# A change to a kernel

A Trainium2 kernel in raw Bass. Each change is traced through the code before it is run; then its result is given, and at the end why.

## The inputs

From the reference program:

~~~python
D_MODEL = 1024
BATCH = 1
SEQ = 512
DEPTH = 1
DEC_BATCH = 1
DEC_SEQ = 512
PAST_LEN = 128
RET_HEADS = 4
RET_DK = 128
RET_DV = 256
RET_CHUNK = 128
ATT_GROUPS = ((128, 1), (512, 4), (2048, 16))
ATT_HEADS_PER_GROUP = 8
ATT_HEADS = ATT_HEADS_PER_GROUP * len(ATT_GROUPS)
ATT_DH = 64
N_EXPERTS = 16
EC_CAPACITY_FACTOR = 2
EXPERT_HIDDEN = 2048
ROPE_THETA = 10000.0
EPS = 1e-6
N_BRANCHES = 2
RQ = RET_HEADS * RET_DK
RV = RET_HEADS * RET_DV
AQ = ATT_HEADS * ATT_DH
A_OUT = ATT_HEADS_PER_GROUP * ATT_DH
IN_COLS = 2 * RQ + 2 * RV + 3 * AQ + N_BRANCHES * D_MODEL
kernel_name = "hybrid_retention_dilated_attn_ec_moe_encoder"
_drawn_inputs = setup_inputs
def setup_inputs(seed: int = 0) -> dict:
    key = jax.random.key(seed)
    ks = jax.random.split(key, 20)
    f32 = jnp.float32
    def nrm(k, shape, scale):
        return jax.random.normal(k, shape, f32) * scale
    base_decay = jnp.log(1.0 - 2.0 ** (-5.0 - jnp.arange(RET_HEADS, dtype=f32)))
    return {
        "x_prompt": nrm(ks[0], (BATCH, SEQ, D_MODEL), 1.0),
        "x_sample": nrm(ks[1], (DEC_BATCH, DEC_SEQ, D_MODEL), 1.0),
        "norm_mix": 1.0 + nrm(ks[2], (DEPTH, D_MODEL), 0.02),
        "w_in": nrm(ks[3], (DEPTH, D_MODEL, IN_COLS), D_MODEL ** -0.5),
        "ret_log_decay_fwd": base_decay[None] * jnp.exp(nrm(ks[4], (DEPTH, RET_HEADS), 0.1)),
        "ret_log_decay_bwd": base_decay[None] * jnp.exp(nrm(ks[5], (DEPTH, RET_HEADS), 0.1)),
        "ret_norm": 1.0 + nrm(ks[6], (DEPTH, RV), 0.02),
        "w_ret_out": nrm(ks[7], (DEPTH, RV, D_MODEL), RV ** -0.5),
        "w_att_out": nrm(ks[8], (DEPTH, A_OUT, D_MODEL), A_OUT ** -0.5),
        "w_out": nrm(ks[9], (DEPTH, D_MODEL, D_MODEL), D_MODEL ** -0.5),
        "norm_ffn": 1.0 + nrm(ks[10], (DEPTH, D_MODEL), 0.02),
        "w_router": nrm(ks[11], (DEPTH, D_MODEL, N_EXPERTS), D_MODEL ** -0.5),
        "w_exp_gate": nrm(ks[12], (DEPTH, N_EXPERTS, D_MODEL, EXPERT_HIDDEN), D_MODEL ** -0.5),
        "w_exp_up": nrm(ks[13], (DEPTH, N_EXPERTS, D_MODEL, EXPERT_HIDDEN), D_MODEL ** -0.5),
        "w_exp_down": nrm(ks[14], (DEPTH, N_EXPERTS, EXPERT_HIDDEN, D_MODEL), EXPERT_HIDDEN ** -0.5),
        "norm_final": 1.0 + nrm(ks[15], (D_MODEL,), 0.02),
    }
def setup_inputs(seed=0):
    import zlib
    import numpy as np
    out = dict(_drawn_inputs(seed))
    spreads = {}
    factors = {'norm_mix': 3.18, 'ret_norm': 4.974, 'norm_ffn': 3.349, 'norm_final': 2.857}
    for name, (base, spread) in spreads.items():
        noise = np.random.default_rng([zlib.crc32(name.encode()), seed]).standard_normal(out[name].shape)
        drawn = base * np.exp(spread * noise) if base else spread * noise
        out[name] = __import__('jax').numpy.asarray(drawn.astype(out[name].dtype))
    for name, factor in factors.items():
        out[name] = (out[name] * factor).astype(out[name].dtype)
    return out
~~~

## The kernel

This version passes the check below. Parts that the changes do not touch are left out, as marked.

~~~python
from contextlib import ExitStack, contextmanager
import numpy as np
import concourse.bass as bass
from concourse import mybir
F32 = mybir.dt.float32
F32R = mybir.dt.float32r
BF16 = mybir.dt.bfloat16
F16 = mybir.dt.float16
U32 = mybir.dt.uint32
ALU = mybir.AluOpType
ACT = mybir.ActivationFunctionType
AXX = mybir.AxisListType.X
P = 128
D = 1024
KC = D // P
T = 512
NB = 2
NT = T // P
RH, RDK, RDV = 4, 128, 256
NG, HG, DH = 3, 8, 64
# ... lines 21 to 23 left out
RES = 4
WIN0 = 64
BLOCK = P // RES
# ... lines 27 to 34 left out
PIECES = ((0, 3), (3, 6), (6, 8))
HALVES = ((0, 4), (4, 8))
# ... lines 37 to 45 left out
OPENING = ((0, 2), (2, 5), (5, 8))
BEGUN = 5
NORM2_PLACE = (0, 3, 1, 2)
WARM_START, WARM_FIRST, WARM_GATHER, WARM_SPLIT, WARM_NORM = 3, 1, 6, 2, 4
WARM_ROUNDS = {1: 1, 2: 1, 3: 1, 4: 1, 5: 1, 6: 1, 7: 1}
MK = 2
MN = 1024
# ... lines 53 to 56 left out
START = 1
# ... lines 58 to 60 left out
    def n(self, more=0):
        return self.items + (self.k + more)
# ... lines 63 to 84 left out
def head_schedule():
# ... lines 86 to 88 left out
    for word in order.split():
# ... lines 90 to 92 left out
        kind, u, i = tiles.pop(0)
# ... lines 94 to 123 left out
def opening_schedule(follows):
    if not follows:
        first = [("Z", WARM_START), ("X", 0), ("F", 0), ("H", 0), ("Z", WARM_FIRST), ("F", 1), ("Q", 2, 0),
# ... lines 127 to 130 left out
    first = [("H", 0), ("Y", 3), ("L", 1), ("Q", 2, 0), ("M", 3), ("H", 1), ("P", 2, 0), ("W", 0), ("N", 2),
# ... lines 132 to 156 left out
def hybrid_encoder(nc, x, w_a, w_b, w_c, w_ca, w_d, w_router, gain_c, gain_rows, decays, norm_final,
# ... lines 158 to 160 left out
    with ctx:
        base = 16512
        cursor = [base]
        def put(name, shape, dt, at=None):
# ... lines 165 to 238 left out
        rot = [put(f"rot{i}", [P, T], F32)[0] for i in range(2)]
        crossed = [put(f"crossed{i}", [P, T], F32)[0] for i in range(2)]
# ... lines 241 to 325 left out
        bank = [ctx.enter_context(nc.psum_tensor(f"bank{i}", [P, 2, 512], F32)) for i in range(4)]
        ps_proj, ps_tr, ps_sc, ps_out = bank
        logits = [a[:, k, 0:NE] for a in (ps_sc, ps_out) for k in range(2)]
        ps_g, ps_t, ps_u, ps_d = bank
        def sem(name):
            return ctx.enter_context(nc.semaphore(name))
# ... lines 332 to 341 left out
        s_proj = sem("tile_projected")
        s_pair_hi = sem("first_group_rotated_hi")
        s_pair_lo = sem("first_group_rotated_lo")
        s_turned_hi = sem("retention_rotated_hi")
        s_turned_lo = sem("retention_rotated_lo")
        s_first_half = sem("values_and_gates_half_projected")
        s_proj_free = [sem(f"projection_read{i}") for i in range(2)]
# ... lines 349 to 363 left out
        s_vlo = sem("retention_values_rests")
        s_xms = sem("token_mean_square_ready")
        s_xstd = sem("token_deviation_ready")
        s_ms = sem("mean_square_ready")
        s_bias = sem("half_mean_square_scaled")
        s_std = sem("deviation_ready")
# ... lines 370 to 375 stand in the diff
        s_decay = sem("decays_ready")
        s_swish = sem("retention_gate_ready")
        s_rvar = sem("retention_inverse_variance")
        s_rrstd = sem("retention_rstd")
        s_rn = sem("retention_normalised")
        s_sm = sem("masked_scores")
        s_same = sem("row_matching_ready")
# ... lines 383 to 428 left out
        s_stored = [sem(f"result_stored{i}") for i in range(2)]
        s_row = sem("last_rows_summed")
        s_rowsq = sem("last_rows_mean_square")
        s_rowvar = sem("last_rows_inverse_variance")
        s_rowrstd = sem("last_rows_rstd")
# ... lines 434 to 441 stand in the diff
        def apart(eng, spacer):
            eng.sem_inc(spacer, 1)
        def mixer_tallies():
            return {"w": Tally(2), "proj": Tally(2), "tr": Tally(2), "sc": Tally(2), "out": Tally(2),
                    "turn": Tally(2), "ret": Tally(), "score": Tally(2),
                    "step": Tally(2), "mix": Tally(), "hi": Tally(), "lo": Tally(),
                    "link": Tally(), "piece": Tally(), "half": Tally(), "first": Tally(), "pair": Tally(), "turned": Tally(),
                    "cut": Tally(), "swap": Tally(), "raw0": Tally(), "raw1": Tally()}
        def some(*names):
            return {k: v for k, v in mixer_tallies().items() if k in names}
# ... lines 452 to 456 left out
        def natural(i):
            return slice(i * P, (i + 1) * P)
        def head_rows(a):
            return slice(DH * a, DH * (a + 1))
# ... lines 461 to 463 left out
        def tile_read(eng, proj):
            eng.wait_ge(s_proj_free[proj.slot], START + proj.lap + 1)
# ... lines 466 to 486 left out
        def kept_rows(r):
            row = RES * P
# ... lines 489 to 491 left out
        def _(sp):
            t = some("w", "proj", "out", "swap")
            w = t["w"]
            def load_unit(src, size):
                sp.wait_ge(s_wlo[w.slot], START + w.lap)
                sp.dma_start(w_raw[w.slot][:, 0:size], src).then_inc(s_wraw[w.slot], 16)
                w.k += 1
            def shift_values():
# ... lines 500 to 504 left out
                sp.wait_ge(s_kept, t["swap"].n() * 16 + 16)
# ... lines 506 to 532 left out
            def load_first_unit(part):
                if part == 0:
                    sp.wait_ge(s_wlo[w.slot], START + w.lap)
                lo, hi = OPENING[part]
# ... lines 537 to 546 left out
            for b in range(NB):
# ... lines 548 to 557 left out
                if b == 0:
                    for dst, src in ((mask0[:, :], mask0_c),
                                     (mask12[:, :], mask12_c), (dist[:, :], dist_c), (gain[:, :], gain_c),
                                     (decay_all[:, :, :], decays), (router[:, :, :], w_router)):
                        sp.dma_start(dst, src).then_inc(s_tables, 16)
                load_pair(0, 1)
                sp.wait_ge(s_proj, START + b * PER_BATCH["proj"])
# ... lines 565 to 580 left out
                sp.wait_ge(s_proj, done + GATES_DONE)
# ... lines 582 to 584 left out
                sp.wait_ge(s_proj, done + ATT_OUT_DONE)
# ... lines 586 to 591 left out
                if b < NB - 1:
                    sp.wait_ge(s_proj, done + COLUMNS_DONE)
                    apart(sp, s_apart_sp)
                    load_tokens(b + 1, range(NT))
            sp.wait_ge(s_proj, START + NB * PER_BATCH["proj"])
# ... lines 597 to 612 left out
            def load_down(e, f):
                for j in range(4):
                    row = MN * f + MK * P * j
# ... lines 616 to 636 left out
        @block.gpsimd
        def _(pool):
            for each in primed:
                pool.sem_inc(each, START)
            t = some("turn", "proj", "w", "piece")
            turn, proj, w, piece = t["turn"], t["proj"], t["w"], t["piece"]
# ... lines 643 to 649 stand in the diff
                proj.k += 1
            def split_piece(size, part):
                lo, hi = PIECES[part]
                cols = slice(size // 8 * lo, size // 8 * hi)
                piece.k += 1
                pool.wait_ge(s_whi, piece.n())
                apart(pool, s_apart_pool)
                ins = pool.tensor_tensor(w_lo[w.slot][:, cols], w_raw[w.slot][:, cols],
                                         w_hi[w.slot][:, cols].bitcast(F32), ALU.subtract)
                if hi == 8:
                    ins.then_inc(s_wlo[w.slot], 1)
                    w.k += 1
            def run(schedule, sizes=None, opening=0):
                sizes = list(sizes) if sizes else None
                for what, *arg in schedule:
# ... lines 665 to 668 left out
                    if what == "W" and sizes is None:
# ... lines 670 to 769 left out
        def _(pe):
            t = some("w", "proj", "tr", "sc", "out", "turn", "ret", "step", "half", "turned", "pair", "cut", "swap")
            w, proj, tr, sc, outs = t["w"], t["proj"], t["tr"], t["sc"], t["out"]
            def project_values(part, i):
# ... lines 774 to 776 left out
                if part == 0 and i < 2:
                    pe.wait_ge(s_proj_free[tile.slot], START + tile.lap)
# ... lines 779 to 786 left out
                if part == 1:
                    last.then_inc(s_proj, 1)
# ... lines 789 to 791 left out
            def project(tokens, opening=None, begin=0, end=None):
                wh, wl = (by_group(a[w.slot][:, :]) for a in (w_hi, w_lo))
                if begin == 0:
                    pe.wait_ge(s_proj_free[proj.slot], START + proj.lap)
# ... lines 796 to 804 left out
                if end is None:
                    last.then_inc(s_proj, 1)
                    proj.k += 1
            def project_pair(wh, wl):
                pe.wait_ge(s_proj_free[proj.slot], START + proj.lap)
# ... lines 810 to 813 left out
                last.then_inc(s_proj, 1)
                proj.k += 1
                t["turn"].k += 1
            def project_out(half, i, mixed):
                pe.wait_ge(s_proj_free[proj.slot], START + proj.lap)
# ... lines 819 to 830 left out
                last.then_inc(s_proj, 1)
                proj.k += 1
            def project_turned(chunks, hi, lo, cc, ready=None, halves=False, begin=0, end=None, later=0):
# ... lines 834 to 838 left out
                if begin == 0:
                    pe.wait_ge(s_proj_free[tile.slot], START + tile.lap)
# ... lines 841 to 851 left out
                if end is None:
                    last.then_inc(s_proj, 1)
# ... lines 854 to 865 left out
            def attention_step(what, arg):
# ... lines 867 to 869 left out
                elif what == "S":
                    i = arg[0]
                    if i == 0:
                        pe.wait_ge(s_pair_lo, t["pair"].n())
                        pe.wait_ge(s_rope, scored[0])
# ... lines 875 to 887 left out
                elif what == "I":
                    pe.wait_ge(s_same, 1)
                    all_read(pe, s_sc_free, sc)
                    pe.wait_ge(s_spread, t["swap"].n(1))
# ... lines 892 to 904 left out
                elif what == "V":
                    all_read(pe, s_tr_free, tr)
                    all_read(pe, s_out_free, outs)
                    pe.wait_ge(s_shifted, t["swap"].n() * 16 * RES)
# ... lines 909 to 922 left out
            def retention_step(what, arg, split):
                ret, cut = t["ret"], t["cut"]
                if what == "K":
                    j = arg[0]
                    pe.wait_ge(s_turned_lo, t["turned"].n())
                    pe.wait_ge(s_sc_free[sc.slot], START + sc.lap)
# ... lines 929 to 933 left out
                elif what == "O":
                    i = arg[0]
                    if i == 0:
                        all_read(pe, s_sc_free, sc)
                        pe.wait_ge(s_swish, ret.n(1))
# ... lines 939 to 951 left out
                elif what == "A":
                    c = arg[0]
                    pe.wait_ge(s_rn, ret.n(1))
# ... lines 955 to 961 left out
            turned, operand, begun, scored = {}, {}, {}, [0]
# ... lines 963 to 1179 left out
            keep_busy(WARM_SPLIT, ps_proj[:, 0, :])
            operand_ready(1)
            gate_cols(True)
            up_cols()
            with rolled(pe, NE - 1, mt, {"unit": 24, "slot": 24, "tr": 6, "step": 2}) as e:
                expert(e, False)
# ... lines 1186 to 1195 stand in the diff
                act.wait_ge(s_wraw[w.slot], 16 * raw.n())
            def split_unit(size, part=None):
                lo, hi = (0, 8) if part is None else part if part in HALVES else PIECES[part]
                cols = slice(size // 8 * lo, size // 8 * hi)
                if lo == 0:
                    loaded(NG if size == KC * NBC else 1)
                act.wait_ge(s_proj, START + began[0])
                act.activation(w_hi[w.slot][:, cols], w_raw[w.slot][:, cols], ACT.Copy)\
                    .then_inc(s_whi, 1)
                if hi == 8:
                    w.k += 1
            def split_out(n):
                loaded(1)
                act.wait_ge(s_proj, START + began[0])
                act.activation(out_hi[n], shaped(w_raw[w.slot], n), ACT.Copy).then_inc(s_whi, 1)
                w.k += 1
            def operand_hi(dst, src, scale=1.0):
                act.activation(dst, src, ACT.Copy, scale=scale).then_inc(s_hi, 1)
                t["hi"].k += 1
            def projected(dst, src):
                act.wait_ge(s_proj, START + proj.n(1))
# ... lines 1217 to 1229 stand in the diff
            def stored(b, norms, mixed):
                for i in norms:
                    act.wait_ge(s_store_n[i], 16 * b)
                if mixed:
                    for each in s_store_x:
                        act.wait_ge(each, 16 * b)
            def attention_step(what, arg, opening=0):
                score = t["score"]
                if what == "R":
                    u, i = arg
                    slot, count = spun.pop((u, i))
                    src = rot[slot][:, :]
# ... lines 1242 to 1255 stand in the diff
                    sc.k += 2
                    act.wait_ge(s_sm, START + score.n(1))
                    for side, scores in enumerate((near, wide)):
                        for a in range(2):
                            last = act.activation(scores[:, i, a, :], scores[:, i, a, :], ACT.Exp,
                                                  bias=stats[:, 0, 0, side, i, a:a + 1], scale=DH ** -0.5,
                                                  accum_out=stats[:, 0, 1, side, i, a:a + 1])
                    last.then_inc(s_exp, 1)
                    score.k += 1
                elif what == "I":
                    t["swap"].k += 1
                    act.wait_ge(s_gap, t["swap"].n())
                    act.activation(share[:, :, :], gap[:, :, :], ACT.Exp).then_inc(s_share, 1)
                elif what == "T":
                    act.wait_ge(s_tr, tr.n(1))
                    act.activation(near[:, arg[0], :, :], ps_tr[:, tr.slot, :].rearrange("p (a n) -> p a n", a=2),
                                   ACT.Copy).then_inc(s_tr_free[tr.slot], 1)
# ... lines 1273 to 1277 left out
            def retention_step(what, arg):
                ret = t["ret"]
                if what == "G":
                    act.wait_ge(s_dexp, ret.n(1))
# ... lines 1282 to 1286 left out
                elif what == "O":
                    i = arg[0]
                    act.wait_ge(s_gated, ret.n() * NT + (i + 1))
# ... lines 1290 to 1292 left out
                    if i == NT - 1:
                        act.wait_ge(s_rvar, ret.n(1))
# ... lines 1295 to 1299 left out
                elif what == "h":
                    two = slice(2 * arg[0], 2 * arg[0] + 2)
                    all_read(act, s_sc_free, sc)
                    act.activation(sd_hi[:, two, :], sd[:, two, :], ACT.Copy).then_inc(s_sdhi, 1)
                elif what == "v":
                    act.wait_ge(s_sc, sc.n())
                    act.activation(v_hi[:, :, :], v_r, ACT.Copy).then_inc(s_vhi, 1)
            scratch = norm2[:, NORM2_PLACE[NT - 1], :]
            def seam_step(what, arg, b):
# ... lines 1309 to 1339 left out
                elif what == "F":
                    lo, hi = OPENING[i]
# ... lines 1342 to 1345 left out
                    act.wait_ge(s_proj, START + began[0])
                    act.activation(by_group(w_hi[w.slot][:, :])[:, :, lo:hi, :],
                                   by_group(w_raw[w.slot][:, :])[:, :, lo:hi, :], ACT.Copy).then_inc(s_whi, 1)
# ... lines 1349 to 1358 left out
                elif what == "N":
# ... lines 1360 to 1362 left out
                    act.activation(norm2_t[:, 0:4, :], ps_tr[:, tr.slot, :].rearrange("p (c n) -> p c n", c=4),
                                   ACT.Copy).then_inc(s_tr_free[tr.slot], 1)
# ... lines 1365 to 1371 left out
            def run(schedule, kind, sizes, b=None):
                sizes = list(sizes)
                for what, *arg in schedule:
                    if what in "XFHYMNLEB" and kind == "open":
                        seam_step(what, arg, b - 1)
                    elif what == "W":
                        split_unit(sizes[0], arg[0])
                        if arg[0] == len(PIECES) - 1:
                            sizes.pop(0)
                    elif what == "u":
                        began[0] = proj.n()
                    elif what == "J":
                        cross(None if kind == "head" else arg[0], arg[1])
                    elif what == "P":
                        u, i = arg
                        if i == 0:
                            began[0] = proj.n()
                        if kind == "head" and (u, i) == (2, 0):
                            act.wait_ge(s_first_half, t["first"].n(1))
                            t["first"].k += 1
                        if kind != "head":
                            if i == 0:
                                act.wait_ge(s_shifted, t["swap"].n() * 16 * RES)
                                act.wait_ge(s_out, START + outs.n())
                            if kind == "open" and b > 0 and i == 0:
                                stored(b, (1,), True)
                            projected(v_a[:, :, i, :], ps_proj[:, proj.slot, 0:NBC].rearrange("p (g n) -> p g n", g=NG))
                        elif u == 1:
                            continue
                        else:
                            if i == 0:
                                act.wait_ge(s_tr, tr.n())
                            sums = (ps_proj, ps_out)[i // 2][:, proj.slot, :]
                            projected(v_g[:, :, i, :], sums.rearrange("p (u n) -> p u n", u=2))
                        proj.k += 1
                    elif what in "RSITUV":
                        attention_step(what, arg, b if kind == "open" else 0)
# ... lines 1409 to 1413 left out
            for b in range(NB):
# ... lines 1415 to 1417 left out
                if b == 0:
                    act.wait_ge(s_tables, 16 * n_tables)
                    act.activation(same[:, :], mask0[:, 3 * WIN * RES:], ACT.Copy).then_inc(s_same, 1)
# ... lines 1421 to 1424 left out
                def mixed_his(first):
                    for cc in range(COLS):
                        act.wait_ge(s_merged, START + t["mix"].n(1))
# ... lines 1428 to 1440 left out
                def first_column():
                    act.wait_ge(s_sc, sc.n())
# ... lines 1443 to 1476 left out
                def next_column(n, last=None):
                    for what, u, cc in column_schedule(False):
                        if cc == 0:
                            began[0] = proj.n()
                        if u == 0:
                            act.wait_ge(s_mixed, t["mix"].n(cc + 1 - COLS))
                        if u < 2:
                            act.wait_ge(s_proj, START + proj.n(1))
                            act.activation(gates[:, u, cc, :], ps_proj[:, proj.slot, :], ACT.Sigmoid)\
                                .then_inc(s_proj_free[proj.slot], 1)
# ... lines 1487 to 1522 left out
            def expert(e):
# ... lines 1524 to 1540 left out
                act.activation(gate_now[:, 0:1], m_gate[:, bass.ds(e, 1)], ACT.Copy).then_inc(s_gnow, 1)
# ... lines 1542 to 1555 left out
            def last_expert():
# ... lines 1557 to 1565 left out
                for half, dst in enumerate((xs_hi[:, 0:KC // 2, :], xs_whole)):
                    act.wait_ge(s_mtr, mtr.n(1))
                    act.activation(dst, ps_t[:, half, :], ACT.Copy).then_inc(s_thi, 1)
                    mtr.k += 1
                act.wait_ge(s_scaled, START + NE - 1)
                act.activation(gate_now[:, 0:1], m_gate[:, NE - 1:NE], ACT.Copy).then_inc(s_gnow, 1)
# ... lines 1572 to 1584 left out
                for half, sums in enumerate((row_first, row_ms)):
                    act.wait_ge(s_row, half + 1)
                    act.wait_ge(s_ysq, NB * NT)
                    cols = slice(512 * half, 512 * (half + 1))
# ... lines 1589 to 1593 left out
                act.activation(hid[:, 512:1024], hid[:, 512:1024], ACT.Copy, scale=row_ms).then_inc(s_rowout, 1)
# ... lines 1595 to 1602 left out
            per = {"raw": 24, "slot": 24, "unit": 24, "done": 24, "tr": 6, "step": 2}
            with rolled(act, NE - 1, mt, per) as e:
                expert(e)
            last_expert()
        @block.vector
        def _(dve):
# ... lines 1609 to 1615 stand in the diff
                dve.wait_ge(s_link, link.n())
            def split_unit(size, part=None):
                lo, hi = (0, 8) if part is None else part if part in HALVES else PIECES[part]
                cols = slice(size // 8 * lo, size // 8 * hi)
                dve.wait_ge(s_whi, t["piece"].n(1))
                ins = dve.tensor_tensor(w_lo[w.slot][:, cols], w_raw[w.slot][:, cols],
                                        w_hi[w.slot][:, cols].bitcast(F32), ALU.subtract)
                t["piece"].k += 1
                if hi == 8:
# ... lines 1625 to 1630 left out
                dve.tensor_tensor(out_lo[n], shaped(w_raw[w.slot], n), out_hi[n].bitcast(F32), ALU.subtract)\
                    .then_inc(s_wlo[w.slot], 1)
                t["piece"].k += 1
                w.k += 1
            def inverse(dst, src, width):
                then(dve.tensor_scalar(dst, src, 1.0 / width, EPS, ALU.mult, ALU.add))
# ... lines 1637 to 1649 stand in the diff
            def share_step():
                dve.wait_ge(s_exp, t["score"].n())
                for side in range(2):
                    own = stats[:, 0, :, 1 - side, :, :].rearrange("p k i a -> p k (i a)")
                    last = dve.tensor_tensor(spread[:, :, :, side, :], own.unsqueeze(1).to_broadcast([P, NT, 2, 8]),
                                             group[:, :].unsqueeze(2).unsqueeze(3).to_broadcast([P, NT, 2, 8]), ALU.mult)
                last.then_inc(s_spread, 1)
                t["swap"].k += 1
                dve.wait_ge(s_swapped, t["swap"].n())
                then(dve.tensor_tensor(picked.rearrange("p (m i a) -> p m i a", i=NT, a=2),
                                       ps_sc[:, 0, 0:P].rearrange("p (m i a) -> p m i a", i=NT, a=2),
                                       group[:, :].unsqueeze(1).unsqueeze(3).to_broadcast([P, 16, NT, 2]), ALU.mult))
# ... lines 1662 to 1668 left out
                dve.wait_ge(s_share, t["swap"].n())
                then(dve.tensor_tensor(gap[:, :, :], share[:, :, :], sums, ALU.mult))
                then(dve.tensor_tensor(total[:, :], gap[:, 0, :], gap[:, 1, :], ALU.add))
                then(dve.reciprocal(total[:, :], total[:, :]))
                then(dve.tensor_tensor(factor[:, :, :, :].rearrange("p s g a -> p (s g a)"), share[:, 0, :], total[:, :],
                                       ALU.mult))
                for i in range(NT):
                    for side, scores in enumerate((near, wide)):
                        for a in range(2):
                            last = dve.tensor_scalar(scores[:, i, a, :], scores[:, i, a, :],
                                                     factor[:, side, i, a:a + 1], None, ALU.mult)
# ... lines 1680 to 1684 left out
            def attention_step(what, arg, att_head):
                score = t["score"]
                if what == "R" and arg[0] is None:
                    u, i = arg
                    slot = spun.pop((u, i))
                    dve.wait_ge(s_turned_hi, t["turned"].n(1))
# ... lines 1691 to 1697 stand in the diff
                    src = rot[slot][:, :]
                    dve.wait_ge(s_pair_hi, t["pair"].n(1))
                    if u == 0:
                        blocks = [a.rearrange("p (i r q) -> p r i q", i=NT, r=RES) for a in (q_lo[:, :], qk_t[0][:, 0, :])]
                        dve.tensor_tensor(blocks[0], src.rearrange("p (r i q) -> p r i q", i=NT, r=RES),
                                          blocks[1].bitcast(F32), ALU.subtract).then_inc(s_pair_lo, 1)
                    else:
# ... lines 1705 to 1711 stand in the diff
                        dve.wait_ge(s_out, START + outs.n())
                    dve.wait_ge(s_sm, START + score.n())
                    for a in range(2):
                        dve.wait_ge(s_sc, sc.n(1))
                        apart(dve, s_apart_dve)
                        at = 2 * P * ((0, 1, 1, 2)[i])
                        dve.tensor_tensor_reduce(
                            out=near[:, i, a, :], in0=ps_sc[:, sc.slot, 0:2 * P], in1=mask0[:, at:at + 2 * P],
                            scale=1.0, scalar=-3.0e38, op0=ALU.add, op1=ALU.max, accum_out=top[:, i, 0, a:a + 1])
                        dve.tensor_tensor_reduce(
                            out=wide[:, i, a, :], in0=ps_sc[:, sc.slot, 2 * P:4 * P], in1=mask12[:, :],
                            scale=1.0, scalar=-3.0e38, op0=ALU.add, op1=ALU.max, accum_out=top[:, i, 1, a:a + 1])\
                            .then_inc(s_sc_free[sc.slot], 1)
                        sc.k += 1
                    all_read(dve, s_sc_free, sc)
                    dve.tensor_scalar(stats[:, 0, 0, :, i, :], top[:, i, :, :], -DH ** -0.5, None, ALU.mult)\
                        .then_inc(s_sm, 1)
                    score.k += 1
# ... lines 1730 to 1745 left out
            def retention_step(what, arg, ret_head):
                ret = t["ret"]
                if what == "G":
# ... lines 1749 to 1751 left out
                    dve.scalar_tensor_tensor(decay[:, :], dist[:, :], decay_cur[:, 1:2], decay[:, :],
                                             ALU.mult, ALU.add).then_inc(s_dexp, 1)
                elif what == "K":
                    j = arg[0]
                    if j == 0:
                        dve.wait_ge(s_decay, ret.n(1))
                    dve.wait_ge(s_sc, sc.n(1))
                    at = P * (NT - 1 - j)
                    dve.scalar_tensor_tensor(sd[:, j, :], ps_sc[:, sc.slot, :], RDK ** -0.5,
                                             decay[:, at:at + T], ALU.mult, ALU.mult)\
                        .then_inc(s_sc_free[sc.slot], 1)
                    sc.k += 1
                elif what == "O":
                    i = arg[0]
                    if i == 0:
                        dve.wait_ge(s_swish, ret.n(1))
                    dve.wait_ge(s_out, START + outs.n(1))
                    dve.tensor_tensor(swish[:, i, :], ps_out[:, outs.slot, 0:RDV], swish[:, i, :],
                                      ALU.mult).then_inc(s_gated, 1)
                    outs.k += 1
                    if i == NT - 1:
                        all_read(dve, s_out_free, outs)
                        inverse(ret_inv, ret_ms, RDV).then_inc(s_rvar, 1)
                        dve.wait_ge(s_rrstd, ret.n(1))
# ... lines 1776 to 1797 left out
            def seam_step(what, arg, b):
                i = arg[-1]
                if what == "X":
# ... lines 1801 to 1805 left out
                    dve.scalar_tensor_tensor(xt[:, i, :], xt[:, i, :], x_rstd[:, i:i + 1], gain_row[:, :],
                                             ALU.mult, ALU.mult).then_inc(s_xn, 1)
                elif what == "D":
# ... lines 1809 to 1812 left out
                    else:
                        dve.wait_ge(s_ms, 2 * b * NT + i + 1)
                        dve.tensor_scalar(half_bias[:, i:i + 1], half_ms[:, i:i + 1], 1.0 / D, EPS,
                                          ALU.mult, ALU.add).then_inc(s_bias, 1)
                    dve.wait_ge(s_proj, START + proj.n(1))
                    dve.tensor_tensor(xr2[:, i, cols], ps_proj[:, proj.slot, :], xr[:, i, cols], ALU.add)\
                        .then_inc(s_proj_free[proj.slot], 1)
# ... lines 1820 to 1822 left out
                elif what == "F":
                    t["piece"].k += 1
                    last = i == len(OPENING) - 1
                    raw, hi, lo = (by_group(a[w.slot][:, :])[:, :, slice(*OPENING[i]), :] for a in (w_raw, w_hi, w_lo))
# ... lines 1827 to 1838 left out
                elif what == "M":
# ... lines 1840 to 1843 left out
                    for half in range(2):
                        cols = slice(T * half, T * (half + 1))
                        dve.scalar_tensor_tensor(norm2[:, NORM2_PLACE[i], cols], xr2[:, i, cols], rstd[:, i:i + 1],
                                                 gain_ffn[:, cols], ALU.mult, ALU.mult).then_inc(s_n2, 1)
# ... lines 1848 to 1862 left out
                elif what == "B":
                    dve.wait_ge(s_tr, tr.n(1))
                    for half in range(2):
                        row = 64 * half + 32 * b
# ... lines 1867 to 1895 left out
            def operand_lo(dst, src, hi, scale=None):
                dve.wait_ge(s_hi, t["hi"].n(1))
# ... lines 1898 to 1908 left out
            for b in range(NB):
# ... lines 1910 to 1919 left out
                def gated(u, cc):
                    dve.wait_ge(s_proj, START + proj.n(1))
                    dve.wait_ge(s_proj_free[proj.slot], START + proj.lap)
                    g = gates[:, 1 if u == 3 else 0, cc, :]
                    dve.tensor_tensor(g, ps_proj[:, proj.slot, :], g, ALU.mult)\
                        .then_inc(s_proj_free[proj.slot], 1)
# ... lines 1926 to 1930 left out
                def mixed_los(first):
                    for cc in range(COLS):
                        operand_lo(mixed_lo[:, bass.ds(first + cc, 1), :], gates[:, 0, cc:cc + 1, :],
                                   mixed_hi[:, bass.ds(first + cc, 1), :]).then_inc(s_mixed, 1)
# ... lines 1935 to 2052 left out
            def transposed_lo(hi, lo, halves=2):
                for half in range(halves):
                    dve.wait_ge(s_thi, mtr.n(1))
                    dve.tensor_tensor(part(lo, half), ps_t[:, half, :].rearrange("p (c n) -> p c n", c=4),
                                      part(hi, half).bitcast(F32), ALU.subtract).then_inc(s_tlo, 1)
# ... lines 2058 to 2083 left out
            def result(i):
                dve.wait_ge(s_yrstd, i // 2 + 1)
                dve.scalar_tensor_tensor(y_tile[i][:, :], y_tile[i][:, :], y_ms[:, i:i + 1],
                                         final_gain[:, :], ALU.mult, ALU.mult).then_inc(s_yout, 1)
            def last_expert():
# ... lines 2089 to 2113 left out
                for half in range(2):
                    cols = slice(512 * half, 512 * (half + 1))
                    dve.wait_ge(s_used, UNITS - 1 + half)
                    dve.scalar_tensor_tensor(hid[:, cols], ps_d[:, half, :], gate_now[:, 0:1], xs[:, cols],
                                             ALU.mult, ALU.add).then_inc(s_row, 1)
# ... lines 2119 to 2127 left out
                dve.tensor_scalar(hid[:, 0:512], hid[:, 0:512], row_ms, None, ALU.mult).then_inc(s_rowout, 1)
# ... lines 2129 to 2144 left out
def rope_tables():
    f = np.float32
    ret_inv = f(1.0) / np.power(f(10000.0), np.linspace(0.0, 1.0, RDK // 2, dtype=f))
    att_inv = np.power(10000.0, -np.arange(0, DH, 2) / DH).astype(f)
    t = np.arange(T)
    token = (RES * (t % P) + t // P).astype(f)
    out = []
    for inv in (ret_inv, att_inv):
        half = len(inv)
        row = np.arange(P)
        angle = (token[None, :] * inv[row % half][:, None]).astype(np.float64)
        sign = np.where(row // half % 2 == 0, -1.0, 1.0)[:, None]
        out.append(np.stack([np.cos(angle), sign * np.sin(angle)], axis=1).astype(f))
    return out
def masks():
    row, col = np.arange(P)[:, None], np.arange(P)[None, :]
    j, r = row % BLOCK, row // BLOCK
    r_key, q_key = np.arange(RES)[None, :, None], np.arange(WIN)[None, None, :]
    near = []
    for ahead in (0, BLOCK // 2, WIN - BLOCK):
        gap = RES * (q_key - ahead - j[:, :, None]) + r_key - r[:, :, None]
        near.append(np.where(np.abs(gap) <= WIN0, 0.0, MASKED).reshape(P, RES, 2, BLOCK).transpose(0, 2, 1, 3)
                    .reshape(P, RES * WIN))
    first = np.concatenate(near + [np.where(row % BLOCK == col % BLOCK, 1.0, 0.0)], axis=1)
    gap = col - row
    second = np.where(np.concatenate([np.abs(gap) <= WIN0, gap % RES == 0], axis=1), 0.0, MASKED)
    return first.astype(mybir.dt.np(BF16)), second.astype(mybir.dt.np(BF16))
def distances():
    q, k = np.arange(P)[:, None, None], np.arange(P)[None, None, :]
    shift = np.arange(-(RES - 1), RES)[None, :, None]
    d = (RES * (k - q) + shift).reshape(P, 7 * P)
    return d.astype(np.float16)
def units(w):
    n, rows, cols = w.shape
    return np.ascontiguousarray(w.reshape(n, rows // P, P, cols).transpose(0, 2, 1, 3).reshape(n, P, -1))
# ... lines 2180 to 2229 left out
~~~

## The check

Each version is built for the chip and then run in the instruction-level simulator with its race detector on. The run must end, and the outputs must be finite and agree with the reference within bounds. A version can fail by a data race, a semaphore race, a deadlock, NaN or inf, wrong values, a read of memory that it has not written, or a refusal by the build. The simulator fills memory that was never written with NaN and refuses most reads of bytes that still belong to an earlier tile.

## Change 1, to the kernel above

~~~diff
--- before.py
+++ after.py
@@ -370,6 +370,7 @@
         s_xn = sem("tile_normalised")
         s_hi = sem("operand_hi")
         s_lo = sem("operand_lo")
+        s_rope_x = sem("rotation_products")
         s_crossed = sem("projection_halves_crossed")
         s_rope = sem("rotated")
         s_dexp = sem("decay_exponents")
@@ -434,8 +435,8 @@
         s_rowout = sem("last_rows_normalised")
         s_rowgain = sem("last_rows_gained")
         s_rows_stored = sem("last_rows_stored")
-        s_apart_sp, s_apart_dve, s_apart_pool, s_apart_pe = (
-            sem(f"apart_{n}") for n in ("sync", "vector", "gpsimd", "tensor"))
+        s_apart_sp, s_apart_dve, s_apart_pool, s_apart_pe, s_apart_act = (
+            sem(f"apart_{n}") for n in ("sync", "vector", "gpsimd", "tensor", "scalar"))
         n_tables = 6
         primed = [*s_wlo, s_proj, s_rope, *s_tr_free, s_lo, *s_proj_free, s_out,
                   *s_out_free, *s_sc_free, s_sm, s_merged, s_scaled, s_added_seen]
@@ -643,7 +644,7 @@
             def add_rotation(u, g, opening=0):
                 if opening and u == 0 and g > 0:
                     pool.wait_ge(s_store_n[g + 1], 16 * opening)
-                tile_read(pool, proj)
+                pool.wait_ge(s_rope_x, turn.n(1))
                 pool.tensor_tensor(rotated(u, g, turn), rot[turn.slot][:, :], crossed[turn.slot][:, :],
                                    ALU.add).then_inc(s_rope, 1)
                 turn.k += 1
@@ -1186,10 +1187,10 @@
             expert(NE - 1, True)
         @block.scalar
         def _(act):
-            t = some("w", "proj", "tr", "sc", "out", "turn", "ret", "score", "mix", "hi", "first", "turned", "swap",
+            t = some("w", "proj", "tr", "sc", "out", "turn", "ret", "score", "mix", "hi", "first", "turned", "pair", "swap",
                      "raw0", "raw1")
             w, proj, tr, sc, outs = t["w"], t["proj"], t["tr"], t["sc"], t["out"]
-            began, spun = [0], {}
+            began, spun, rests = [0], {}, {}
             def loaded(transfers):
                 raw = t[("raw0", "raw1")[w.slot]]
                 raw.k += transfers
@@ -1217,13 +1218,16 @@
                 act.activation(dst, src, ACT.Copy).then_inc(s_proj_free[proj.slot], 1)
             def cross(u, i):
                 turn, width = t["turn"], DH // 2 if u is not None else RDK // 2
-                act.wait_ge(s_proj, START + proj.n(1))
+                if turn.slot in rests:
+                    act.wait_ge(*rests.pop(turn.slot))
                 act.wait_ge(s_rope, START + turn.n(-1))
-                for at in range(0, P, 2 * width):
-                    low, high = slice(at, at + width), slice(at + width, at + 2 * width)
-                    act.activation(crossed[turn.slot][low, :], ps_proj[high, proj.slot, :], ACT.Copy)
-                    last = act.activation(crossed[turn.slot][high, :], ps_proj[low, proj.slot, :], ACT.Copy)
-                last.then_inc(s_crossed, 1)
+                projected(rot[turn.slot][:, :], ps_proj[:, proj.slot, :])
+                tile_read(act, proj)
+                apart(act, s_apart_act)
+                for at in range(0, P, DH // 2):
+                    partner = at ^ width
+                    act.dma_start(crossed[turn.slot][at:at + DH // 2, :], rot[turn.slot][partner:partner + DH // 2, :])\
+                        .then_inc(s_crossed, 16)
                 turn.k += 1
                 spun[u, i] = (1 - turn.slot, turn.n())
                 proj.k += 1
@@ -1242,14 +1246,18 @@
                     act.wait_ge(s_rope, START + count)
                     if u is None:
                         t["turned"].k += 1
+                        rests[slot] = (s_turned_lo, t["turned"].n())
                         act.activation(rqk_hi[:, i, :], src, ACT.Copy).then_inc(s_turned_hi, 1)
-                    elif u == 0:
+                    else:
+                        t["pair"].k += 1
+                        rests[slot] = (s_pair_lo, t["pair"].n())
+                    if u == 0:
                         if opening:
                             stored(opening, (0,), False)
                         act.activation(qk_t[0][:, 0, :].rearrange("p (i r q) -> p r i q", i=NT, r=RES),
                                        src.rearrange("p (r i q) -> p r i q", i=NT, r=RES), ACT.Copy)\
                             .then_inc(s_pair_hi, 1)
-                    else:
+                    elif u == 1:
                         act.activation(qk_t[0][:, 1, :], src, ACT.Copy).then_inc(s_pair_hi, 1)
                 elif what == "S":
                     i = arg[0]
@@ -1609,7 +1617,7 @@
             t = some("w", "piece", "proj", "tr", "sc", "out", "turn", "ret", "score", "step", "hi", "lo",
                      "link", "mix", "turned", "pair", "cut", "swap")
             w, proj, tr, sc, outs, link = t["w"], t["proj"], t["tr"], t["sc"], t["out"], t["link"]
-            spun, rests = {}, {}
+            spun = {}
             def then(ins):
                 ins.then_inc(s_link, 1)
                 link.k += 1
@@ -1637,13 +1645,10 @@
                 return dve.reciprocal(dst, dst)
             def rotate(u, i):
                 turn, table = t["turn"], rope_r if u is None else rope_a
-                if turn.slot in rests:
-                    dve.wait_ge(*rests.pop(turn.slot))
-                dve.wait_ge(s_rope, START + turn.n(-1))
-                dve.wait_ge(s_crossed, turn.n(1))
+                dve.wait_ge(s_crossed, turn.n(1) * 16 * P // (DH // 2))
                 dve.tensor_tensor(crossed[turn.slot][:, :], crossed[turn.slot][:, :], table[:, 1, :], ALU.mult)
-                dve.tensor_tensor(rot[turn.slot][:, :], ps_proj[:, proj.slot, :], table[:, 0, :], ALU.mult)\
-                    .then_inc(s_proj_free[proj.slot], 1)
+                dve.tensor_tensor(rot[turn.slot][:, :], rot[turn.slot][:, :], table[:, 0, :], ALU.mult)\
+                    .then_inc(s_rope_x, 1)
                 spun[u, i] = turn.slot
                 turn.k += 1
                 proj.k += 1
@@ -1691,7 +1696,6 @@
                     dve.tensor_tensor(rqk_lo[:, i, :], rot[slot][:, :], rqk_hi[:, i, :].bitcast(F32),
                                       ALU.subtract).then_inc(s_turned_lo, 1)
                     t["turned"].k += 1
-                    rests[slot] = (s_turned_lo, t["turned"].n())
                 elif what == "R":
                     u, i = arg
                     slot = spun.pop((u, i))
@@ -1705,7 +1709,6 @@
                         dve.tensor_tensor(k_lo[:, :], src, qk_t[0][:, 1, :].bitcast(F32), ALU.subtract)\
                             .then_inc(s_pair_lo, 1)
                     t["pair"].k += 1
-                    rests[slot] = (s_pair_lo, t["pair"].n())
                 elif what == "S":
                     i = arg[0]
                     if i == 0:
~~~

### Trace

1. Hunks in order.
- New semaphore `s_rope_x`.
- New semaphore `s_apart_act`.
- gpsimd `add_rotation`: `tile_read` becomes a wait on `s_rope_x`.
- scalar tallies gain `pair`, and a dictionary `rests`.
- scalar `cross`: two activations per block pair from PSUM into `crossed` become one PSUM copy into `rot[slot]`, then four DMAs from `rot` to `crossed`, each adding 16 to `s_crossed`.
- scalar "R": records `rests`, counts `pair`, and the branches are re-cut.
- vector: `rests` is removed.
- vector `rotate`: loses two waits, multiplies `rot` in place, and signals `s_rope_x` instead of `s_proj_free`.

2. Are the new names and operands legal? Both semaphores are made by `sem(...)` and neither is in `primed`, so both start at 0. The pool wait `turn.n(1)` is 1 on the first trip, and `rotate` has incremented once by then. The total semaphore count cannot be formed from the printed lines; two are added. The DMAs go SBUF to SBUF from the scalar queue with no cast or transpose.

3. Is the partner mapping right? For attention `width` is 32: `at` = 0, 32, 64, 96 gives partners 32, 0, 96, 64. The removed code swapped [0:32] with [32:64] and [64:96] with [96:128], the same mapping. For retention `width` is 64: partners 64, 96, 0, 32, which is the old swap of [0:64] with [64:128]. Four blocks of 32 partitions cover all 128 rows, so the values agree.

4. Does the scalar copy free the PSUM tile correctly? `projected` waits `START + proj.n(1)` and its activation increments `s_proj_free[proj.slot]`. The vector increment it replaces is gone, so the count stays one per tile. The vector engine no longer touches that PSUM tile, so PE may refill it after the copy. `tile_read(act, proj)` then waits `START + proj.lap + 1`, met by the copy's own completion, so the DMAs do not read `rot` before the copy lands. `apart` only adds an increment between that wait and the first DMA.

5. Is `rot[slot]` free when rotation k overwrites it? The last users are from rotation k-2. `act.wait_ge(s_rope, START + turn.n(-1))` demands k-1 additions, so additions 0 to k-2 are finished. The scalar engine's own "R" read is covered by its `rests` wait: vector raises `s_pair_lo` or `s_turned_lo` only after waiting for the `s_pair_hi` or `s_turned_hi` that this read increments. The vector remainder read is covered by `rests.pop(turn.slot)`: in "R" the recorded slot is `1 - turn.slot` taken after `turn.k += 1`, the slot just used. The counts match too: the scalar side increments `pair` or `turned` and records n(); the vector side increments the same semaphore once per "R". Where "R" does not occur, no remainder read was recorded before either.

6. Is `crossed[slot]` free for the DMA write? Its last reader is the gpsimd addition of k-2, covered by the same `s_rope` wait. The vector write to it in k-2 came before `s_rope_x`, which that addition waited for. The `s_rope` wait removed from `rotate` is inherited through scalar, DMA and `s_crossed`, provided `s_crossed` means what the wait assumes.

7. Does the vector in-place write of `rot` wait for the DMA reads? `dve.wait_ge(s_crossed, turn.n(1) * 16 * P // (DH // 2))` is 64 for rotation 0, 128 for rotation 1, and 64(k+1) for rotation k. Four DMAs of 16 make 64 per rotation, so the arithmetic agrees. If only those 64 have arrived, all four reads and writes have landed.

8. Can other increments reach that value? Take rotations 0 and 1. At rotation 1 scalar waits `s_rope >= START + 0`, already met by the priming; `rests` has no entry for slot 1; it waits for tile 1's `s_proj`. PE produces tile 1 in the other slot without needing anything beyond an earlier `s_proj_free`, and rotation 0's `s_proj_free` fires at the copy, before its DMAs. None of these printed waits says that rotation 0's DMAs have completed. Scalar may therefore issue rotation 1's four DMAs while rotation 0's are in flight, adding to the same `s_crossed`.

9. Follow it. Vector waits for 64. Three DMAs of rotation 0 (48) plus one of rotation 1 (16) also make 64. Partial engine increments can mix as well. Vector could then multiply `crossed[0]` before its fourth block has landed, and overwrite `rot[0]` while a DMA still reads it. A middle trip k is the same: `turn.n(-1)` demands additions through k-2, while rotation k-1 may still be in its DMAs.

10. Does queue order close it? All eight DMAs are on the scalar queue, but the Trainium skill (DMA page) says completion is not FIFO per issuing engine and that two DMAs in flight on one semaphore can satisfy a wait too early; it calls for one semaphore per in-flight slot. A 32-partition copy runs on up to 16 engines that finish independently. So queue order gives no closure.

11. Could an "R" between the two crossings close it? Scalar "R" waits `s_rope >= START + count`, which includes that rotation itself. If R of k-1 always stood before J of k, the DMAs would be ordered. The schedules holding "J" and "R" are mostly left out. The wait `turn.n(-1)` and the two slots of `rot` and `crossed` allow two rotations at once, and `add_rotation(u, g)` also serves groups other than the first, while scalar's attention "R" writes only `qk_t[0]`. The printed lines do not show the closing order.

12. Contrast with the other DMA waits: `s_wraw` is per slot and its refill waits `s_wlo[w.slot]`; `s_tables` is waited at the full `16 * n_tables`. Each is separated or waited at its total. `s_crossed` was a safe single semaphore while scalar activations, completing in order, incremented it.

13. Deadlock? Scalar's new wait at J(k) is on the vector remainder of k-2, which needs scalar's earlier `s_pair_hi` or `s_turned_hi`. Vector at rotation k-1 needs DMAs already issued. In a common schedule order no cycle appears; the unseen order is not guessed at.

14. Weighing: mapping, counts, PSUM release and buffer reuse hold. The fault is the single `s_crossed` shared by two rotations' DMAs with no printed wait between them, so a threshold can be met by different increments. It is structural, though in real time a projection may outlast the small DMAs, and left-out schedule entries could order them. The forecast is a semaphore race at the `s_crossed` wait in `rotate`, with moderate confidence.

Verdict before the run: it fails with a semaphore race (chance of passing: 41 in 100).

### Result

The version failed with a semaphore race.

~~~text
SemaphoreRace: Activation (I-6461) increments semaphore 154:projection_halves_crossed from 64 to 80 and is not ordered after DVE (I-8416)'s wait for it >= 64, which can be met by Activation (I-6452) (incremented it to 16), Activation (I-6453) (incremented it to 32), Activation (I-6454) (incremented it to 48), Activation (I-6455) (incremented it to 64) and also by Activation (I-6453) (incremented it to 32), Activation (I-6454) (incremented it to 48), Activation (I-6455) (incremented it to 64) and this update: on hardware the wait may pass after either.
~~~

## Trying a fix

Step 9 found this: DVE's wait for 64 is rotation 0's, I-6452 to I-6455 are its four DMAs, and I-6461, from 64 to 80, is rotation 1's first. Scalar must see rotation k-1's full 64k before issuing; that orders every later increment and needs no extra semaphore.

~~~diff
--- before.py
+++ after.py
@@ -1224,4 +1224,5 @@
                 projected(rot[turn.slot][:, :], ps_proj[:, proj.slot, :])
                 tile_read(act, proj)
+                act.wait_ge(s_crossed, turn.n() * 16 * P // (DH // 2))
                 apart(act, s_apart_act)
                 for at in range(0, P, DH // 2):
~~~

Before rotation k, `turn.n()` is k, so scalar waits for exactly the 64k issued so far, 0 on the first trip. Rotation k's increments then come after all counted ones, and vector's 64(k+1) needs its own four. The DMAs need nothing further from any engine once issued, so no deadlock cycle is added. The overlap of DMAs with the PSUM copy stays. The risk left is a second fault in the unprinted schedules, such as scalar overwriting `rot` earlier than vector did. Chance of passing: 77 in 100.

The patched version passed the check.

The run confirms that scalar's wait for 64k before rotation k's DMAs ends the race, and that no second fault or deadlock shows in the simulator; the patched version was not run on a chip. It cures the fault: vector's 64(k+1) can be met only with all four of rotation k's DMAs. It gives up the overlap of two rotations' DMAs, but keeps the DMA crossing and the early PSUM release.

## Why change 1 failed

The rule that decides the case is the Trainium skill's (DMA page): completion is not FIFO per issuing engine, so a later DMA's increments can fill the count of a wait meant for an earlier one on the same semaphore. A later increment is safe when it is ordered after that wait, or after all the increments that the wait counted. The four DMAs of one rotation may share the semaphore, because the wait asks for their total.

Before the change, `last`, a scalar activation, added 1 per rotation in a strict FIFO queue, so a later increment came after the ones that vector's wait counted.

A chip could be harmed: the same page reports stale partitions measured on trn2 for two DMAs in flight that shared a semaphore.

The trace in hindsight. Steps 8 to 10 decided it, and they hold. Step 9's sum of three DMAs of rotation 0 and one of rotation 1 is the message's second combination.

Step 11 left open whether an unseen "R" between two crossings orders the DMAs; the message settles that it does not for this pair. Steps 5 and 13 rested in part on left-out schedule order. The failing run stopped at the first fault and did not test them, but the patched version kept those waits and buffers and ran to the end without a race or a deadlock.

To carry over. When a crossing done by engine instructions becomes several DMAs counted on one semaphore, check whether the next trip's DMAs can be issued when neither the first trip's DMAs have all completed nor the wait for their full count has passed; the issuing queue does not order their completion.
